# A change to a kernel

A Trainium2 kernel in raw Bass. Each change is traced through the code before it is run; then its result is given, and at the end why.

## The inputs

From the reference program:

~~~python
D_MODEL = 1024
BATCH = 1
SEQ = 1024
DEPTH = 1
DEC_BATCH = 8
DEC_SEQ = 8
PAST_LEN = 4096
PAGE_SIZE = 128
POOL_WINDOWS = (2, 4, 8, 16)
POOL_GROUPS = len(POOL_WINDOWS)
POOL_GROUP_DIM = D_MODEL // 8
POOL_DIM = POOL_GROUPS * POOL_GROUP_DIM
POOL_STATE = max(POOL_WINDOWS) - 1
N_HEADS = 8
QK_NOPE = 64
QK_ROPE = 32
QK_HEAD = QK_NOPE + QK_ROPE
V_HEAD = 64
Q_LORA = 384
KV_LORA = 256
ATTN_DIM = N_HEADS * V_HEAD
ROPE_THETA = 10000.0
SCALE = QK_HEAD ** -0.5
Q_BLOCK = 128
NEG = -1e30
N_BRANCH = 2
OFF_KV = Q_LORA
OFF_KR = OFF_KV + KV_LORA
OFF_POOL = OFF_KR + QK_ROPE
OFF_GATE = OFF_POOL + POOL_DIM
IN_COLS = OFF_GATE + N_BRANCH * D_MODEL
PEER_HEADS = 8
PEER_NKEYS = 128
PEER_EXPERTS = PEER_NKEYS * PEER_NKEYS
PEER_QDIM = 256
PEER_HALF = PEER_QDIM // 2
PEER_TOPK = 16
PEER_BLOCK = 128
EPS = 1e-6
kernel_name = 'pool_mla_peer_hybrid_step'
~~~

The reference program's inputs, by name, type and shape:

~~~text
x_prompt: float32 [1, 1024, 1024]
x_sample: float32 [8, 8, 1024]
cache_ckv: float32 [1, 320, 128, 256]
cache_krope: float32 [1, 320, 128, 32]
state_pool: float32 [1, 8, 15, 512]
page_table: int32 [8, 32]
norm1_w: float32 [1, 1024]
w_in: float32 [1, 1024, 3232]
q_lat_norm_w: float32 [1, 384]
w_q_up: float32 [1, 384, 8, 96]
kv_lat_norm_w: float32 [1, 256]
w_uk: float32 [1, 256, 8, 64]
w_uv: float32 [1, 256, 8, 64]
q_norm_w: float32 [1, 96]
k_norm_w: float32 [1, 96]
w_attn_br: float32 [1, 512, 1024]
pool_lin_w: float32 [1, 4, 128, 128]
pool_scale: float32 [1, 512]
w_pool_br: float32 [1, 512, 1024]
w_out: float32 [1, 1024, 1024]
norm2_w: float32 [1, 1024]
peer_w_q: float32 [1, 1024, 2048]
peer_keys: float32 [1, 8, 2, 128, 128]
peer_u: float32 [1, 16384, 1024]
peer_v: float32 [1, 16384, 1024]
~~~

## The kernel

This version passes the check below. Parts that the changes do not touch are left out, as marked.

~~~python
from contextlib import ExitStack
import concourse.bass as bass
from concourse import mybir
F32 = mybir.dt.float32
U32 = mybir.dt.uint32
I32 = mybir.dt.int32
ALU = mybir.AluOpType
ACT = mybir.ActivationFunctionType
AX = mybir.AxisListType.X
ds = bass.ds
D, SEQ, DB, DQ = 1024, 1024, 8, 8
P = 128
KD = D // P
NS = DB * DQ
TOK = SEQ + NS
PT = SEQ // P
H, DN, DR, DH = 8, 64, 32, 96
QL, KL = 384, 256
G, STATE = 4, 15
PAD = 16
PAGE, NPAGES, NPHYS = 128, 32, 320
GP = 4
NK, TOPK = 128, 16
GROUPS = NPAGES // GP
PGW = KL + 1 + DR
NEXP = NK * NK
ROUTES = PT * H + H // 2
NU = ROUTES * TOPK
NEG = -1e30
LOWEST = -3.0e38
EPS = 1e-6
RING = 8
VRING = 11
DIAGS = 3
# ... lines 35 to 41 stand in the diff
    def at(self, word, parts, *dims):
        n = 1
        for d in dims:
            n *= d
        v = self.tensor[0:parts, word:word + n]
        if len(dims) == 2:
            return v.rearrange("p (a b) -> p a b", a=dims[0])
        if len(dims) == 3:
            return v.rearrange("p (a b c) -> p a b c", a=dims[0], b=dims[1])
        return v
def need(eng, sem, value):
    if value > 0:
        eng.wait_ge(sem, value)
GROUPS_OF = (2, 3, 3)
CONSTS = [("ident", P), ("ones", P), ("causal", P), ("page_mask", NS), ("iota16", TOPK), ("w1", KD), ("wq_lat", 3),
# ... lines 57 to 67 left out
def build(nc, I, O):
    with ExitStack() as ctx:
        ar = Arena(ctx.enter_context(nc.sbuf_tensor("arena", [P, TOP], F32)))
        const = ctx.enter_context(nc.sbuf_tensor("const", [P, CONST_COLS], F32))
        C, col = {}, 0
# ... lines 73 to 76 left out
        for name, shape in (("new_rows", [NS, KL + DR]), ("s_dram", [ROUTES, P, 2 * NK]), ("h_dram", [TOK, D]), ("xn2_dram", [TOK, D]),
                            ("xns_dram", [P, KD, NS]), ("zls_dram", [P, G, NS]), ("qls_dram", [P, 2, H * NS]), ("qrs_dram", [DR, H * NS]),
                            ("kn_dram", [H * DN, SEQ]), ("kr_dram", [H * DR, SEQ]), ("vv_dram", [SEQ, H * DN])):
            env[name] = nc.dram_tensor(name, shape, F32, kind="Internal").ap()
        sem = lambda n: ctx.enter_context(nc.semaphore(n))
        ps = ctx.enter_context(nc.psum_tensor("ps", [P, 8, 512], F32))
# ... lines 83 to 96 left out
        after = groups[1:] + [None]
# ... lines 98 to 123 left out
            main = Main("PE", pe, ex.tensor(pe))
# ... lines 125 to 155 left out
class Main:
    def __init__(self, name, eng, program):
        self.name, self.eng, self.program, self.at = name, eng, program, 0
    def to(self, slot):
        while self.at < slot:
            next(self.program)
            self.at += 1
        return self.eng
# ... lines 164 to 166 left out
class Now:
    def __init__(self, eng):
        self.eng = eng
    def to(self, slot):
        return self.eng
# ... lines 172 to 181 left out
    def at(self, name, part=0.0):
# ... lines 183 to 185 left out
    def after(self, name, more=0):
# ... lines 187 to 191 left out
class Group:
    def __init__(self, i, tile0, tiles, base, rate):
        self.i, self.tile0, self.tiles, self.base = i, tile0, tiles, base
        self.T, self.first, self.last = tiles * P, i == 0, tile0 + tiles == PT
# ... lines 196 to 239 left out
        for t in range(tiles):
            p.piece(f"tp{t}", 2.1, 2 if t == 0 else 0.5)
# ... lines 242 to 244 left out
        self.at, self.after = p.at, p.after
# ... lines 246 to 249 left out
class Prompt:
    def __init__(self, env, r0, extra, sem, ps, rt, ex, groups):
        self.nc, self.I, self.O, self.C, self.env, self.ps, self.rt, self.ex, self.groups = (
            env["nc"], env["I"], env["O"], env["C"], env, ps, rt, ex, groups)
# ... lines 254 to 264 left out
        self.wukT, self.qlat0, self.qrope0 = take(H, KL), take(2, H * NS), take(H * NS)
        self.us, self.uspart = take(G, DB * (STATE + DQ)), [take(DB, STATE + DQ) for _ in range(2)]
        self.rows, self.zls = take(KL + DR), take(G, NS)
# ... lines 268 to 281 left out
        (self.s_done, self.max_done, self.exp_done, self.t_done, self.t_out, self.pv_done, self.o_out, self.at_done, self.at_out) = (
            sem("c_" + n) for n in ("s", "max", "exp", "t", "t_out", "pv", "o_out", "at", "at_out"))
# ... lines 284 to 286 left out
        (self.h_done, self.h_out, self.root2_done, self.xn2_done, self.tp_done, self.tp_out, self.rows_stored) = (
            sem("f_" + n) for n in ("h", "h_out", "root2", "xn2", "tp", "tp_out", "rows"))
# ... lines 289 to 305 left out
    def slot(self, s):
# ... lines 307 to 390 left out
    def v_need(self, par, tile):
        return 16 * ((tile + 1 - par) // 2)
# ... lines 393 to 407 left out
        sp = main.to(0 if g.first else self.groups[g.i - 1].at("s1"))
        I, cols = self.I, self.cols(g)
# ... lines 410 to 428 left out
    def load_item(self, sp, g, j):
        I = self.I
        src = (I["w_front"][j] if j < 11 else I["w_uk"] if j == 11 else I["w_uv"] if j == 12 else I["w_qu"][j - 13] if j < 17 else I["pool_lin"])
        width = 1024 if j < 13 else 768 if j < 17 else 512
        sp.dma_start(self.slot(j % 3)[:, 0:width], src).then_inc(self.w_in[j % 3], 16)
# ... lines 434 to 441 left out
        sp = main.to(g.after("k3"))
        sp.wait_ge(self.up_done, 10 * g.i + 4)
        self.load_item(sp, g, 14)
    def keep(self, main, g):
        O, T = self.O, g.T
        sp = main.to(g.after("k3"))
# ... lines 448 to 450 left out
        sp.dma_start(O["kropeT"][:, self.cols(g)], self.krT(g)[0:DR, 0:T]).then_inc(self.out_stored, 16)
        if g.first:
            sp.dma_start(O["ckvT"][:, :, SEQ:SEQ + NS], self.cT(g)[:, :, T:]).then_inc(self.out_stored, 16)
            sp.dma_start(O["kropeT"][:, SEQ:SEQ + NS], self.krT(g)[0:DR, T:]).then_inc(self.out_stored, 16)
# ... lines 455 to 459 left out
        sp = main.to(g.after(f"v{g.tiles - 1}"))
        sp.wait_ge(self.v_done, g.tile0 + g.tiles)
        self.load_item(sp, g, 15)
        for s in range(6):
            sp = main.to(g.after(f"sk{s}", 1))
            sp.wait_ge(self.head_out, 12 * g.i + 1 + s)
            dst = self.env["kn_dram"][s * P:(s + 1) * P, self.cols(g)] if s < 4 else self.env["kr_dram"][(s - 4) * P:(s - 3) * P, self.cols(g)]
            sp.dma_start(dst, self.k_out6(g)[:, s, 0:g.T]).then_inc(self.k_stored, 16)
# ... lines 468 to 475 left out
        sp = main.to(g.after("q5"))
# ... lines 477 to 482 left out
    def load_key(self, sp, g, h):
        n, kT = (g.tile0 + g.tiles) * P, self.kT(h % 2)
        sp.dma_start(kT[0:DN, 0:n], self.env["kn_dram"][h * DN:(h + 1) * DN, 0:n]).then_inc(self.kT_in[h % 2], 16)
        sp.dma_start(kT[64:96, 0:n], self.env["kr_dram"][h * DR:(h + 1) * DR, 0:n]).then_inc(self.kT_in[h % 2], 16)
    def load_keys(self, main, g):
        sp = main.to(g.after("lin3", 1))
# ... lines 489 to 491 left out
        for par in range(2):
            sp.wait_ge(self.v_stored[par], self.v_need(par, tiles))
# ... lines 494 to 518 left out
        I, last = self.I, len(g.units) - 1
# ... lines 520 to 544 left out
        I, last = self.I, len(g.units) - 1
# ... lines 546 to 548 left out
        sp = main.to(g.after(f"a{last - 2}"))
        sp.wait_ge(self.s_done, g.unit0 + last + 1)
        sp.dma_start(self.m_ring(0), I["w_merge"][0]).then_inc(self.m_in[0], 16)
        sp = main.to(g.after("a_end"))
# ... lines 553 to 560 left out
        sp = main.to(g.after("branch6"))
# ... lines 562 to 564 left out
        sp = main.to(g.after("gate7"))
# ... lines 566 to 568 left out
        sp = main.to(g.after("branch7"))
# ... lines 570 to 573 left out
    def keep_rows(self, main, g):
        env = self.env
        for t in range(g.tiles):
            tile = g.tile0 + t
            dst = slice(tile * P, (tile + 1) * P)
            sp = main.to(g.at(f"tp{t}"))
            sp.wait_ge(self.h_out, tile + 1)
            sp.dma_start(env["h_dram"][dst, :], self.x_row(t)).then_inc(self.rows_stored, 16)
            sp.wait_ge(self.xn2_done, tile + 1)
            sp.dma_start(env["xn2_dram"][dst, :], self.xn2(t)).then_inc(self.rows_stored, 16)
# ... lines 584 to 588 left out
        sp = main.to(g.at("s0"))
# ... lines 590 to 592 left out
    def store_scores(self, sp, g, x):
# ... lines 594 to 597 left out
        for q in range(4):
            dst = by_unit[g.tile0 + lo:g.tile0 + hi, 4 * m + q, 32 * i:32 * i + 32, :].rearrange("t p c -> p t c")
            src = self.score_rows(g, x % 2)[32 * q:32 * q + 32, 0:hi - lo]
            sp.dma_start(dst, src.rearrange("p t s k -> p t (s k)")).then_inc(self.stored[x % 2], 16)
    def keep_first(self, main, g, following):
        sp, env = main.to(0), self.env
        for t in range(g.tiles):
            dst = slice(t * P, (t + 1) * P)
            sp.wait_ge(self.h_out, t + 1)
            sp.dma_start(env["h_dram"][dst, :], self.x_row(t)).then_inc(self.rows_stored, 16)
            sp.wait_ge(self.xn2_done, t + 1)
            sp.dma_start(env["xn2_dram"][dst, :], self.xn2(t)).then_inc(self.rows_stored, 16)
# ... lines 610 to 639 left out
        sp = main.to(g.after("s_end", 1))
# ... lines 641 to 675 left out
    def pe_project(self, main, g):
        t, ps, i, N = self.nc.tensor, self.ps, g.i, g.N
# ... lines 678 to 681 left out
        need(pe, self.k_out, g.sets0)
# ... lines 683 to 741 left out
    def pe_heads(self, main, g):
        t, ps, i, N, T = self.nc.tensor, self.ps, g.i, g.N, g.T
# ... lines 744 to 775 left out
        if g.first:
# ... lines 777 to 779 left out
            t.transpose(ps[0:NS, 5, KL:KL + DR], self.krT(g)[0:DR, T:T + NS], self.C["ident"][0:DR, 0:DR]).then_inc(self.sample_done, 1)
# ... lines 781 to 804 left out
        for c in range(G):
# ... lines 806 to 814 left out
            t.matmul(ps[:, 2 + c % 2, 0:N], self.slot(2)[:, c * P:(c + 1) * P], self.uP(g)[:, c, PAD:PAD + N], start=True, stop=True).then_inc(self.lin_done, 1)
# ... lines 816 to 827 left out
    def pe_attention(self, main, g):
        t, ps, i = self.nc.tensor, self.ps, g.i
# ... lines 830 to 848 left out
        def transposed(pe, u, part):
# ... lines 850 to 852 left out
            if before:
                pe.wait_ge(self.t_out, before)
# ... lines 855 to 858 left out
        def weighed(pe, u, part):
            h, q = g.units[u]
            blocks = g.tile0 + q + 1
            pe.wait_ge(self.t_out, self.rounds_before[i, u] + part + 1)
# ... lines 863 to 918 left out
        t, ps, i, T = self.nc.tensor, self.ps, g.i, g.T
# ... lines 920 to 941 left out
        t, ps = self.nc.tensor, self.ps
# ... lines 943 to 947 left out
        t, ps, mixed = self.nc.tensor, self.ps, self.mixed(g)
# ... lines 949 to 964 left out
        t, ps, i, mixed = self.nc.tensor, self.ps, g.i, self.mixed(g)
# ... lines 966 to 982 left out
    def pe_scores(self, main, g):
        t, ps = self.nc.tensor, self.ps
        xn2T = self.xn2T(g)
        def keys(pe, e):
            j, lo, hi = g.steps[e]
            n = g.sets0 + e
            pe.wait_ge(self.q_out, n + 1)
            if e >= 2:
                pe.wait_ge(self.k_out, n - 1)
            for q in range(lo, hi):
                last = t.matmul(ps[:, self.key_bank(g, e), q * P:(q + 1) * P], self.qb(g, e % 2)[:, q * P:(q + 1) * P], self.p_item(g, j)[:, 8, :],
                                start=True, stop=True)
            last.then_inc(self.k_done, 1)
# ... lines 996 to 1025 left out
    def act_project(self, main, g):
        s, ps, i, N = self.nc.scalar, self.ps, g.i, g.N
# ... lines 1028 to 1031 left out
        for half in range(2):
            if half:
                act.wait_ge(self.ss_done, 4 * i + 1)
            s.activation(sq[:, :, :], xnT[:, 4 * half:4 * half + 4, :], ACT.Square).then_inc(self.sq_done, 1)
# ... lines 1036 to 1040 left out
        for j in range(9):
# ... lines 1042 to 1044 left out
            if j < 3:
# ... lines 1046 to 1048 left out
                s.activation(qlat[:, j, :], bank, ACT.Copy).then_inc(self.chunk_out, 1)
            elif j < 5:
# ... lines 1051 to 1055 left out
                s.activation(cT[:, j - 3, :], bank, ACT.Copy).then_inc(self.chunk_out, 1)
            else:
                s.activation(uP[:, j - 5, PAD:], bank, ACT.Copy).then_inc(self.chunk_out, 1)
            if j == 4:
                s.activation(self.rr(g, 1), ps[:, 5, 0:N], ACT.Sqrt, bias=self.C["eps"], scale=1.0 / QL).then_inc(self.std_done, 1)
            if j == 7:
                act.wait_ge(self.ss_done, 4 * i + 4)
                act.wait_ge(self.xn_done, KD * i + KD)
                s.activation(self.rr(g, 0), ps[:, 4, 0:N], ACT.Sqrt, bias=self.C["eps"], scale=1.0 / KL).then_inc(self.std_done, 1)
    def act_heads(self, main, g):
        s, ps, i, N, T = self.nc.scalar, self.ps, g.i, g.N, g.T
        sq, raw = self.sq(g), self.raw(g)
        def square(act, u, src, rows=P):
            if u == 0:
                act.wait_ge(self.ss_done, 4 * i + 4)
            elif u >= 2:
                act.wait_ge(self.picked, 11 * i + u - 1)
            s.activation(sq[0:rows, u % 2, :], src, ACT.Square).then_inc(self.squared, 1)
        for u in range(4):
# ... lines 1075 to 1077 left out
            s.activation(raw[:, u, :], bank, ACT.Copy).then_inc(self.up_out, 1)
# ... lines 1079 to 1084 left out
        for n in range(g.tiles):
# ... lines 1086 to 1088 left out
            s.activation(self.v_stage(tile % 2), ps[:, 2 + n % 2, :], ACT.Copy).then_inc(self.v_out, 1)
        if g.first:
            act.wait_ge(self.sample_done, 1)
            s.activation(self.rows[0:NS, 0:KL], ps[0:NS, 5, 0:KL], ACT.Copy).then_inc(self.sample_out, 1)
            s.activation(self.rows[0:NS, KL:KL + DR], ps[0:NS, 5, KL:KL + DR], ACT.Copy).then_inc(self.sample_out, 1)
        for u in range(4):
# ... lines 1095 to 1099 left out
            s.activation(raw[:, u, :], bank, ACT.Copy).then_inc(self.up_out, 1)
# ... lines 1101 to 1107 left out
        for c in range(G):
# ... lines 1109 to 1112 left out
            s.activation(self.zl(g)[:, c, :], ps[:, 2 + c % 2, 0:N], ACT.Copy, scale=self.C["half_scale"][:, c:c + 1]).then_inc(self.zl_done, 1)
        if g.first:
            self.early_tanh(act, g, 0)
            s.drain()
            s.activation(self.zls, self.zl(g)[:, :, T:], ACT.Copy).then_inc(self.sample_out, 1)
            self.early_tanh(act, g, 1)
            act.wait_ge(self.sample_done, 2)
            for k in range(2):
                for h in range(H):
                    last = s.activation(by_batch(self.qlat0[:, k, :], h), ps[:, 2 + k, h * NS:(h + 1) * NS].rearrange("p (b q) -> p b q", b=DB), ACT.Copy)
            last.then_inc(self.sample_out, 1)
            for h in range(H):
                last = s.activation(by_batch(self.qrope0, h)[64:96], self.qT(g)[64:96, h, T:].rearrange("p (b q) -> p b q", b=DB), ACT.Copy)
            last.then_inc(self.sample_out, 1)
    def act_attention(self, main, g):
        s, ps, i = self.nc.scalar, self.ps, g.i
        st, n = self.stats(), len(g.units)
        def exps(u):
# ... lines 1131 to 1133 left out
            need(act, self.o_out, g.unit0 + u - 3 if u >= 4 else 0)
# ... lines 1135 to 1138 left out
        def copied(u, part):
# ... lines 1140 to 1142 left out
            need(act, self.pv_done, g.unit0 + u)
            s.activation(self.prT()[:, lo:hi], ps[:, 6, 0:hi - lo], ACT.Copy).then_inc(self.t_out, 1)
# ... lines 1145 to 1160 left out
        for q in range(g.tiles):
            act = main.to(g.after(f"at{q}"))
            act.wait_ge(self.at_done, g.tile0 + q + 1)
            s.activation(self.attnT(g)[:, :, q * P:(q + 1) * P], ps[:, 2 + q % 2, :].rearrange("p (k t) -> p k t", k=4), ACT.Copy,
# ... lines 1165 to 1172 left out
        s, ps, i, T = self.nc.scalar, self.ps, g.i, g.T
# ... lines 1174 to 1179 left out
    def square_rows(self, act, g, q):
        s, st, tile = self.nc.scalar, self.stats(), g.tile0 + q
        act.wait_ge(self.h_out, tile + 1)
        s.activation(self.xn2(q), self.x_row(q), ACT.Square, accum_out=st[:, 8 + q:9 + q])
        s.drain()
        s.activation(st[:, 12 + q:13 + q], st[:, 8 + q:9 + q], ACT.Sqrt, bias=self.C["eps"], scale=1.0 / D).then_inc(self.root2_done, 1)
    def copy_rows(self, act, g, q):
        act.wait_ge(self.tp_done, g.tile0 + q + 1)
        self.nc.scalar.activation(self.xn2T(g)[:, :, q * P:(q + 1) * P], self.ps[:, 2 + 2 * q:4 + 2 * q, :].rearrange("p a (b c) -> p (a b) c", b=4),
                                  ACT.Copy).then_inc(self.tp_out, 1)
    def act_out(self, main, g):
# ... lines 1191 to 1198 left out
        for q in range(g.tiles):
            self.copy_rows(main.to(g.after(f"tp{q}")), g, q)
    def act_scores(self, main, g):
        s, ps = self.nc.scalar, self.ps
        for e, (j, lo, hi) in enumerate(g.steps):
# ... lines 1204 to 1210 left out
            s.activation(self.qb(g, e % 2)[:, lo * P:hi * P], ps[:, 2 + e % 2, lo * P:hi * P], ACT.Copy).then_inc(self.q_out, 1)
# ... lines 1212 to 1228 left out
        v, ps, i, N = self.nc.vector, self.ps, g.i, g.N
# ... lines 1230 to 1264 left out
        v, ps, i, N = self.nc.vector, self.ps, g.i, g.N
# ... lines 1266 to 1302 left out
    def windows(self, main, g):
        v, i, T, uP, us4, C = self.nc.vector, g.i, g.T, self.uP(g), self.us4, self.C
# ... lines 1305 to 1316 left out
        for c in range(G):
            dve = main.to(g.at(f"q{c}"))
            src, ssrc = uP[:, c, 0:PAD + T], us4[c]
            for lv in range(c + 1):
                lo, sh = (2 << lv) - 1, 1 << lv
                dst, sdst = self.part(step % 2)[:, 0:PAD + T], self.uspart[step % 2]
                v.tensor_tensor(dst[:, lo:], src[:, lo:], src[:, lo - sh:PAD + T - sh], ALU.add)
# ... lines 1324 to 1327 left out
                src, ssrc = dst, sdst
            width = 2 << c
            if g.first:
                zs = uP[:, c, PAD + T:].rearrange("p (b q) -> p b q", b=DB)
                v.scalar_tensor_tensor(out=zs, in0=ssrc[:, :, STATE:], scalar=1.0 / width, in1=us4[c][:, :, STATE:], op0=ALU.mult, op1=ALU.subtract)
                v.tensor_tensor(src[:, PAD:2 * PAD], src[:, PAD:2 * PAD], C["invcnt"][:, c * PAD:(c + 1) * PAD], ALU.mult)
                v.drain()
                v.tensor_tensor(uP[:, c, PAD:2 * PAD], src[:, PAD:2 * PAD], uP[:, c, PAD:2 * PAD], ALU.subtract)
            lo = 2 * PAD if g.first else PAD
            v.scalar_tensor_tensor(out=uP[:, c, lo:PAD + T], in0=src[:, lo:], scalar=1.0 / width, in1=uP[:, c, lo:PAD + T],
                                   op0=ALU.mult, op1=ALU.subtract)
            v.drain().then_inc(self.z_done, 1)
    def dve_attention(self, main, g):
        v, ps, st, n = self.nc.vector, self.ps, self.stats(), len(g.units)
        def maxima(u):
            dve.wait_ge(self.s_done, g.unit0 + u + 1)
            width = (g.tile0 + g.units[u][1] + 1) * P
            S = ps[:, 2 + 2 * (u % 2):4 + 2 * (u % 2), :].rearrange("p a b -> p (a b)")
            v.tensor_tensor(S[:, width - P:width], S[:, width - P:width], self.C["causal"], ALU.add)
            v.drain()
            v.tensor_reduce(out=st[:, u % 2:u % 2 + 1], in_=S[:, 0:width], axis=AX, op=ALU.max, negate=True).then_inc(self.max_done, 1)
# ... lines 1349 to 1355 left out
        maxima(0)
        maxima(1)
        for u in range(n):
# ... lines 1359 to 1361 left out
            if u + 2 < n:
                dve = main.to(g.at(f"a{u}", 0.7) + 1)
                maxima(u + 2)
# ... lines 1365 to 1371 left out
        v, ps, i, T = self.nc.vector, self.ps, g.i, g.T
# ... lines 1373 to 1394 left out
    def dve_out(self, main, g):
# ... lines 1396 to 1402 left out
        for q in range(g.tiles):
            self.norm_rows(main.to(g.at(f"tp{q}")), g, q)
    def dve_scores(self, main, g):
        v, ps, rt = self.nc.vector, self.ps, self.rt
        for e, (j, lo, hi) in enumerate(g.steps):
# ... lines 1408 to 1421 left out
            elif e == 0:
# ... lines 1423 to 1429 left out
class Route:
    def __init__(self, env, sem):
        self.nc, self.C, self.ids, self.gates, ar = env["nc"], env["C"], env["ids"], env["gates"], env["ar"]
# ... lines 1433 to 1449 left out
    def load(self, sp, u):
        need(sp, self.s_used, u)
        sp.dma_start(self.s.rearrange("p a b -> p (a b)"), self.scores[u]).then_inc(self.s_in, 16)
    def softmax(self, act, u):
        act.wait_ge(self.b_done, u + 1)
        need(act, self.done, u)
# ... lines 1456 to 1514 left out
class Experts:
    XBUF = 5
    def __init__(self, env, sem, ps, rt):
        self.nc, self.I, self.O, self.C, self.env, self.rt, ar = env["nc"], env["I"], env["O"], env["C"], env, rt, env["ar"]
# ... lines 1519 to 1543 left out
        self.v_count, at, self.tile_counts = [], [0] * 4, []
# ... lines 1545 to 1561 left out
    def gather(self, ring, slot, col, table, done):
        self.nc.gpsimd.indirect_dma_start(out=ring[:, slot, :], out_offset=None, in_=self.I[table],
                                          in_offset=bass.IndirectOffsetOnAxis(ap=self.ids[:, col:col + 1], axis=0)).then_inc(done[slot], 16)
# ... lines 1565 to 1568 left out
    def pool(self, pool):
        for k in range(SLOTS):
            if k < NU:
# ... lines 1572 to 1580 left out
                need(pool, self.u_used, k - RING + 1)
# ... lines 1582 to 1587 left out
    def sync(self, sp):
        for k in range(SLOTS):
# ... lines 1590 to 1592 left out
            if r == 80 and t < PT:
                rows = P if t + 1 < PT else NS
                need(sp, self.stored, 16 * t)
                sp.dma_start(self.rows[0:rows], self.env["xn2_dram"][(t + 1) * P:(t + 1) * P + rows, :]).then_inc(self.xt_in, 16)
            t, r = divmod(k - LAG, 128)
            if 0 <= t <= PT and r == (112 if t < PT else 40):
                rows = P if t < PT else NS
                sp.wait_ge(self.x_set, min(4 * t + 4, 4 * PT - 2))
                need(sp, self.stored, 16 * t)
# ... lines 1602 to 1613 left out
    def tensor(self, pe):
        for k in range(SLOTS):
            q = k - LAG
            if q >= 0 and (q + 1) % self.width(q) == 0:
# ... lines 1618 to 1621 left out
                if r == w - 1:
                    need(pe, self.collected, t)
# ... lines 1624 to 1632 left out
    def replicate(self, act, jg):
# ... lines 1634 to 1638 left out
        for i in range(4):
            last = self.nc.scalar.activation(self.xrep[jg % self.XBUF][32 * i:32 * i + 32, :], self.rows[32 * j:32 * j + 32, :], ACT.Copy)
# ... lines 1641 to 1724 left out
class Pages:
    PPB = NPAGES + 1
    def __init__(self, env, w, sem, ps, first):
        self.nc, self.I, self.C, self.env, self.first, ar = env["nc"], env["I"], env["C"], env, first, env["ar"]
# ... lines 1729 to 1734 left out
            return ar.at(w - n, parts, *dims)
        self.pages, self.new_page, self.wuk = [take(P, GP, PGW) for _ in range(3)], take(P, PGW), take(P, 2, 512)
        self.cTp, self.sqp = take(P, 2, KL + P), take(P, 2, 512)
        self.krsq, self.sskr, self.ssn, self.rk = take(P, GP + 1, DR), take(P, GP + 1), take(P, GP + 1, H), take(P, GP + 1, H)
        self.scs, self.pmax = [take(P, GP + 1, NS) for _ in range(2)], take(P, NS)
        small = take(NS, 8)
        self.m, self.mnew, self.negm, self.corr, self.gmax, self.rl = (small[:, j:j + 1] for j in range(6))
        self.diag, self.acc, self.lat = take(NS, NS), take(NS, KL + 1), take(NS, KL)
        self.qlat, self.qropes = take(P, 2, H * NS), [take(P, GP, NS) for _ in range(2)]
        self.table, self.ropes = take(1, DB * NPAGES).bitcast(I32), take(P, GP * DR)
# ... lines 1745 to 1753 stand in the diff
        self.page_in = [sem(f"d_page_in{par}") for par in range(3)]
        (self.t_done, self.t_out, self.key_done, self.s_done, self.ksq_done, self.ks_done, self.kr_sq, self.norm_in, self.norm_root,
         self.scaled, self.pm_done, self.pmT_done, self.m_done, self.corr_done, self.mb_done, self.shift_done, self.exp_done,
         self.pv_done, self.acc_out, self.lat_done, self.latT_done, self.latT_out) = (sem("d_" + n) for n in (
             "t_done", "t_out", "key", "s", "ksq", "ks", "kr_sq", "norm_in", "norm_root", "scaled", "pm", "pmT", "m", "corr",
             "mb", "sub", "exp", "pv", "acc_out", "lat", "latT", "latT_out"))
    def group(self, gi):
        b, g = divmod(gi, GROUPS)
        return b, g, gi % 3, GP + (g == GROUPS - 1), b * Pages.PPB + g * GP, self.first + gi * PAGE_SLOTS
    def load_first(self, sp):
        sp.dma_start(self.table, self.I["page_table"]).then_inc(self.loaded, 16)
        sp.dma_start(self.wuk, self.I["w_uk"]).then_inc(self.loaded, 16)
# ... lines 1766 to 1769 left out
    def load_rope(self, sp, b, done):
        for j in range(GP):
            sp.dma_start(self.qropes[b % 2][j * DR:(j + 1) * DR, j, :], self.env["qrs_dram"][:, b * NS:(b + 1) * NS]).then_inc(done, 16)
    def load_new(self, sp, b):
        need(sp, self.pv_done, b * GROUPS)
        rows = self.env["new_rows"]
        sp.dma_start(self.new_page[0:DQ, 1:PGW], rows[b * DQ:b * DQ + DQ, :]).then_inc(self.new_in, 16)
        if b + 1 < DB:
            self.load_rope(sp, b + 1, self.new_in)
    def load_group(self, sp, gi):
        par = gi % 3
        need(sp, self.pv_done, gi - 2)
        for j in range(GP):
            page = sp.value_load(self.table[0:1, gi * GP + j:gi * GP + j + 1], min_val=0, max_val=NPHYS - 1)
            sp.dma_start(self.pages[par][:, j, 1:PGW], self.I["cache"][ds(page, 1)].rearrange("a p c -> (a p) c")).then_inc(self.page_in[par], 16)
    def sync(self, main):
        sp = main.to(self.first - 6)
        self.load_first(sp)
        self.load_new(sp, 0)
        for gi in range(3):
            self.load_group(sp, gi)
        for gi in range(1, DB * GROUPS):
            b, g, par, n, at, slot = self.group(gi)
            sp = main.to(slot + PAGE_SLOTS + 1)
            if gi + 2 < DB * GROUPS:
# ... lines 1795 to 1797 left out
    def clear(self, main, prompt):
# ... lines 1799 to 1802 left out
        g.memset(self.new_page, 0.0)
        g.drain()
        g.memset(self.new_page[:, 0:1], 1.0)
        for s in range(2):
            g.memset(self.qropes[s], 0.0)
        for par in range(3):
            for j in range(GP):
                g.memset(self.pages[par][:, j, 0:1], 1.0)
        g.drain().then_inc(self.zeroed, 1)
    def source(self, j, par):
# ... lines 1813 to 1832 stand in the diff
            need(pe, self.shift_done, gi - 1)
        out = self.small_ps[gi % 2][:, j * NS:(j + 1) * NS]
        for k in range(2):
            last = t.matmul(out, self.cTp[:, j % 2, k * P:(k + 1) * P], self.qlat[:, k, b * NS:b * NS + NS], start=j + k == 0, stop=False)
        if j == GP - 1:
            if b:
                pe.wait_ge(self.new_in, 16 * (1 + GP) * b)
            last = t.matmul(self.small_ps[gi % 2][:, 0:GP * NS], self.cTp[:, 1, KL:KL + P], self.qropes[b % 2].rearrange("p a c -> p (a c)"), start=False, stop=n == GP)
        elif j == GP:
            last = t.matmul(out, self.cTp[0:DR, 0, KL:KL + P], self.qropes[b % 2][0:DR, 0, :], start=False, stop=True)
# ... lines 1843 to 1848 stand in the diff
        self.nc.tensor.matmul(self.spread[gi % 2], self.C["ones"][0:NS, :], self.diag, start=True, stop=True).then_inc(self.mb_done, 1)
    def weigh(self, pe, n, gi, par):
        pe.wait_ge(self.exp_done, gi + 1)
        need(pe, self.acc_out, gi)
        for j in range(n):
            last = self.nc.tensor.matmul(self.acc_ps[0:NS, 0:KL + 1], self.scs[gi % 2][:, j, :], self.source(j, par)[:, 0:KL + 1], start=j == 0, stop=j == n - 1)
        last.then_inc(self.pv_done, 1)
    def group_arrived(self, pe, gi, b, n, par):
# ... lines 1857 to 1867 stand in the diff
        last = DB * GROUPS
        for gi in range(last + 2):
            b, g, par, n, at, slot = self.group(gi)
            pe = main.to(slot)
            if gi < last:
                self.group_arrived(pe, gi, b, n, par)
# ... lines 1874 to 1910 stand in the diff
            self.nc.scalar.activation(self.krsq[:, GP, :], self.new_page[:, KL + 1:PGW], ACT.Square)
        self.nc.scalar.activation(self.krsq[:, 0:GP, :], self.pages[par][:, :, KL + 1:PGW], ACT.Square)
        self.nc.scalar.drain().then_inc(self.kr_sq, 1)
    def root(self, act, n, gi):
        act.wait_ge(self.norm_in, gi + 1)
        self.nc.scalar.activation(self.rk[:, 0:n, :], self.rk[:, 0:n, :], ACT.Sqrt, bias=self.C["eps"], scale=1.0 / DH).then_inc(self.norm_root, 1)
    def correct(self, act, gi):
        act.wait_ge(self.m_done, gi + 1)
        self.nc.scalar.activation(self.corr, self.m, ACT.Exp, bias=self.negm).then_inc(self.corr_done, 1)
    def exponentials(self, act, n, gi):
# ... lines 1921 to 1931 stand in the diff
        for gi in range(last + 2):
            b, g, par, n, at, slot = self.group(gi)
            act = main.to(slot)
            if gi < last:
# ... lines 1936 to 1953 stand in the diff
        v.memset(self.m, NEG)
        v.memset(self.acc, 0.0)
        v.drain()
    def key_norm(self, dve, j, at):
        dve.wait_ge(self.ksq_done, at + j + 1)
        self.nc.vector.tensor_reduce(out=self.ssn[:, j, :], in_=self.sqp[:, j % 2, :].rearrange("p (h d) -> p h d", h=H), axis=AX,
                                     op=ALU.add).then_inc(self.ks_done, 1)
    def norm_sum(self, dve, n, gi):
        v = self.nc.vector
        dve.wait_ge(self.kr_sq, gi + 1)
# ... lines 1964 to 1967 left out
    def scale(self, dve, n, at, gi):
# ... lines 1969 to 1975 left out
        v.tensor_tensor(sc[:, 0:n, :].rearrange("p a (h q) -> p (a h) q", h=H),
                        self.small_ps[gi % 2][:, 0:n * NS].rearrange("p (a q) -> p a q", q=DQ), rkb, ALU.mult).then_inc(self.scaled, 1)
# ... lines 1978 to 1982 left out
    def new_maximum(self, dve, gi):
# ... lines 1984 to 1989 left out
        v.tensor_scalar(self.diag, self.C["ident"][0:NS, 0:NS], self.mnew, None, ALU.mult)
# ... lines 1991 to 1996 left out
    def accumulate(self, dve, gi):
# ... lines 1998 to 2001 left out
        v.scalar_tensor_tensor(out=self.acc, in0=self.acc, scalar=self.corr, in1=self.acc_ps[0:NS, 0:KL + 1], op0=ALU.mult,
                               op1=ALU.add).then_inc(self.acc_out, 1)
        v.drain()
    def divide(self, dve, b):
# ... lines 2006 to 2008 left out
        need(dve, self.latT_done, b)
        v.tensor_scalar(self.lat, self.acc[:, 1:KL + 1], self.rl, None, ALU.mult).then_inc(self.lat_done, 1)
# ... lines 2011 to 2013 left out
    def vector(self, main):
        main.to(self.first)
        self.start_batch()
        last = DB * GROUPS
        for gi in range(last + 2):
            b, g, par, n, at, slot = self.group(gi)
            dve = main.to(slot + 1)
            if 1 <= gi <= last:
                self.scale(dve, self.group(gi - 1)[3], self.group(gi - 1)[4], gi - 1)
            if gi >= 2:
                self.accumulate(dve, gi - 2)
# ... lines 2025 to 2034 stand in the diff
                    if j == n - 1:
                        self.norm_sum(dve, n, gi)
class Sample:
    def __init__(self, env, w, over, sem, ps, pg, pr):
        self.nc, self.I, self.C, self.env, self.pg, ar = env["nc"], env["I"], env["C"], env, pg, env["ar"]
        def take(*dims):
            nonlocal w
            n = 1
            for d in dims:
# ... lines 2044 to 2062 left out
        self.AT = pg.group(DB * GROUPS + 1)[5] + 6
        self.ps = ps
        self.uv_in, self.x_in, self.wout_in = sem("s_uv_in"), sem("s_x_in"), sem("s_wout_in")
        self.res_in, self.p_in = sem("s_res_in"), [sem(f"s_p_in{s}") for s in range(2)]
        (self.uv_done, self.at_out, self.h_done, self.h_out, self.std_done, self.xn_done, self.t_done, self.t_out) = (
             sem("s_" + n) for n in ("uv", "at_out", "h", "h_out", "std", "xn", "t", "t_out"))
# ... lines 2069 to 2072 left out
        self.m0, self.w0, self.s0, self.stored0, self.rows0 = KD * n, 64 * (n + 1), steps_before(n), 16 * steps_before(n), 32 * PT
    def last_store(self):
        return self.AT + 19 + 4 * KD + 4 * H + 1
    def sync(self, main):
        env = self.env
        sp = main.to(self.AT - 12)
# ... lines 2079 to 2082 left out
        sp = main.to(self.AT)
        sp.wait_ge(self.pg.latT_out, DB)
# ... lines 2085 to 2093 left out
        sp = main.to(self.AT + 6 + 4 * KD - 4)
# ... lines 2095 to 2097 left out
        sp = main.to(self.AT + 6 + 4 * KD + 10)
# ... lines 2099 to 2102 left out
        for h in range(H):
            sp = main.to(self.AT + 19 + 4 * KD + 4 * h + 4)
            if h + 1 < H:
                for s in range(2):
                    sp.wait_ge(self.k_done, self.s0 + 2 * h + s + 1)
                    sp.dma_start(self.pring[s], self.I["w_peer"][2 * h + 2 + s]).then_inc(self.p_in[s], 16)
            sp.wait_ge(self.k_out, self.s0 + h + 1)
# ... lines 2110 to 2115 left out
    def tensor(self, main):
        t, ps = self.nc.tensor, self.ps
        pe = main.to(self.AT + 1)
        pe.wait_ge(self.uv_in, 16)
        pe.wait_ge(self.pg.latT_out, DB)
# ... lines 2121 to 2128 left out
        for d in range(KD):
# ... lines 2130 to 2139 left out
            for a, src in enumerate((self.attnT, self.zls)):
                for k in range(4):
                    last = t.matmul(branch[:, a * NS:(a + 1) * NS], ring[:, 16 + 4 * a + k, :], src[:, k, 0:NS], start=k == 0, stop=k == 3)
# ... lines 2143 to 2152 left out
        for k in range(KD):
            last = t.transpose(ps[:, 4, k * NS:(k + 1) * NS], self.xn[0:NS, k * P:(k + 1) * P], self.C["ident"][0:NS, 0:NS])
        last.then_inc(self.t_done, 1)
        pe.wait_ge(self.t_out, 1)
        for h in range(H):
            for s in range(2):
                pe = main.to(self.AT + 19 + 4 * KD + 4 * h + 2 * s)
                pe.wait_ge(self.p_in[s], 16 * (h + 1))
                if h:
                    pe.wait_ge(self.q_out, self.s0 + 2 * h + s - 1)
# ... lines 2163 to 2166 left out
                pe.wait_ge(self.q_out, self.s0 + 2 * h + s + 1)
                if h >= 2:
                    pe.wait_ge(self.k_out, self.s0 + h - 1)
                t.matmul(ps[0:NS, 2 + h % 2, s * P:(s + 1) * P], self.qb[:, s, :], self.pring[s][:, 8, :], start=True, stop=True).then_inc(self.k_done, 1)
    def scalar(self, main):
        s, ps = self.nc.scalar, self.ps
        act = main.to(self.AT + 2)
        act.wait_ge(self.uv_done, H)
        s.activation(self.attnT, ps[:, 6, 0:4 * NS].rearrange("p (a b) -> p a b", a=4), ACT.Copy, scale=0.5).then_inc(self.at_out, 1)
# ... lines 2176 to 2183 left out
        s.activation(self.xn[0:NS], self.x[0:NS], ACT.Square, accum_out=self.st[0:NS, 0:1])
# ... lines 2185 to 2188 left out
        s.activation(self.xn2T.rearrange("p a b -> p (a b)"), ps[:, 4, :], ACT.Copy).then_inc(self.t_out, 1)
        for h in range(H):
            for i in range(2):
                act = main.to(self.AT + 19 + 4 * KD + 4 * h + 2 * i + 1)
                act.wait_ge(self.q_done, self.s0 + 2 * h + i + 1)
                if h:
                    act.wait_ge(self.k_done, self.s0 + 2 * h + i - 1)
                s.activation(self.qb[:, i, :], ps[:, 6 + i, 0:NS], ACT.Copy).then_inc(self.q_out, 1)
    def vector(self, main):
        v, ps = self.nc.vector, self.ps
# ... lines 2199 to 2215 left out
        for h in range(H):
            dve = main.to(self.AT + 19 + 4 * KD + 4 * h + 4)
            dve.wait_ge(self.k_done, self.s0 + 2 * h + 2)
# ... lines 2219 to 2221 left out
_OUTS = {"y_prompt": (SEQ, D), "y_sample": (NS, D), "ckvT": (P, 2, TOK), "kropeT": (DR, TOK),
         "poolT": (P, G, STATE), "poolsT": (P, G, DB, STATE)}
def constants():
    import numpy as np
    ident = np.eye(P, dtype=np.float32)
# ... lines 2227 to 2233 left out
    half = DR // 2
# ... lines 2235 to 2239 left out
    return dict(ident=ident, causal=causal, page_mask=page_mask, iota16=np.tile(np.arange(TOPK), (P, 1)),
                invcnt=np.tile(inv.reshape(1, -1), (P, 1)), stack=np.tile(np.eye(32), (4, 1)),
                pick_pair=np.arange(14)[None, :] == 6 + np.arange(P)[:, None] // DN,
                pick_quad=np.arange(12)[None, :] == 4 + np.arange(P)[:, None] // DR), cos, sin
def kernel(**inp):
# ... lines 2245 to 2247 left out
    A = {k: np.asarray(v) for k, v in inp.items()}
# ... lines 2249 to 2255 left out
    o_kr, o_pool, o_gate = QL + KL, QL + KL + DR, QL + KL + DR + G * P
    swap = np.r_[DR // 2:DR, 0:DR // 2]
# ... lines 2258 to 2265 left out
    spread = np.stack([np.arange(H)[:, None] == 2 * s + pairs[None, :] for s in range(4)]
                      + [np.arange(H)[:, None] == 4 * c + np.arange(P)[None, :] // DR for c in range(2)], axis=1)
# ... lines 2268 to 2276 left out
    keys = A["peer_keys"][0].reshape(2 * H, NK, P).transpose(0, 2, 1)
    peer_w = np.stack([np.concatenate([chunked(A["peer_w_q"][0][:, j * P:(j + 1) * P]), keys[j][:, None, :]], axis=1) for j in range(2 * H)])
    arrays = {
# ... lines 2280 to 2282 left out
        "w_uk": chunked(A["w_uk"][0].reshape(KL, H * DN)).reshape(P, 1024), "w_ukT": A["w_uk"][0].transpose(2, 1, 0),
        "w_uv": chunked(A["w_uv"][0].reshape(KL, H * DN)).reshape(P, 1024), "pool_lin": A["pool_lin_w"][0].transpose(1, 0, 2).reshape(P, G * P),
# ... lines 2285 to 2299 left out
    ckv = got["ckvT"].transpose(2, 1, 0).reshape(TOK, KL)
    kro = got["kropeT"].T
    return (got["y_prompt"].reshape(1, SEQ, D), got["y_sample"].reshape(DB, DQ, D),
            ckv[0:SEQ].reshape(1, 1, SEQ, KL), kro[0:SEQ].reshape(1, 1, SEQ, DR),
            got["poolT"].transpose(2, 1, 0).reshape(1, 1, STATE, G * P),
            ckv[SEQ:SEQ + NS].reshape(1, DB, DQ, KL), kro[SEQ:SEQ + NS].reshape(1, DB, DQ, DR),
            got["poolsT"].transpose(2, 3, 1, 0).reshape(1, DB, STATE, G * P))
~~~

## The check

Each version is built for the chip and then run in the instruction-level simulator with its race detector on. The run must end, and the outputs must be finite and agree with the reference within bounds. A version can fail by a data race, a semaphore race, a deadlock, NaN or inf, wrong values, a read of memory that it has not written, or a refusal by the build. The simulator fills memory that was never written with NaN and refuses most reads of bytes that still belong to an earlier tile.

## Change 1, to the kernel above

~~~diff
--- before.py
+++ after.py
@@ -35,7 +35,7 @@
 LAG = 20
 SLOTS = NU + LAG
 PAGE_SLOTS = 7
-KEY_AT = (1, 2, 3, 5, 6)
+KEY_AT = (2, 3, 4, 5, 6)
 class Arena:
     def __init__(self, tensor):
         self.tensor = tensor
@@ -1745,9 +1745,11 @@
         self.over = w
         self.latT = take(P, 2, H * NS)
         self.end = w
-        self.tp, self.key, self.acc_ps = (ps[:, 2 + j, :] for j in range(3))
-        self.small_ps = [ps[:, 5 + j, :] for j in range(2)]
+        self.tps, self.keys_ps = [ps[:, 2, KL * x:KL * x + KL] for x in range(2)], [ps[:, b, :] for b in (3, 7)]
+        self.acc_ps, self.small_ps = ps[:, 4, :], [ps[:, 5 + j, :] for j in range(2)]
+        self.ropeT = self.acc_ps[:, KL + NS:KL + NS + P]
         s0 = (GP + 1) * NS
+        self.latT_ps = [sp[:, s0:s0 + 2 * NS] for sp in self.small_ps]
         self.maxT, self.spread = [sp[0:NS, s0:s0 + P] for sp in self.small_ps], [sp[:, s0 + P:s0 + P + NS] for sp in self.small_ps]
         assert s0 + P + NS <= 512
         self.loaded, self.new_in, self.zeroed = sem("d_loaded"), sem("d_new_in"), sem("d_zeroed")
@@ -1813,20 +1815,21 @@
         return self.pages[par][:, j, :] if j < GP else self.new_page
     def transposes(self, pe, j, at, par):
         t, src = self.nc.tensor, self.source(j, par)
-        need(pe, self.t_out, at + j)
+        tp = self.tps[(at + j) % 2]
+        need(pe, self.t_out, at + j - (1 if j != 1 else 0))
         for k in range(2):
-            last = t.transpose(self.tp[:, k * P:(k + 1) * P], src[:, 1 + k * P:1 + (k + 1) * P], self.C["ident"])
+            last = t.transpose(tp[:, k * P:(k + 1) * P], src[:, 1 + k * P:1 + (k + 1) * P], self.C["ident"])
         if j == 1:
-            last = t.transpose(self.tp[:, KL:KL + P], self.ropes, self.C["ident"])
+            last = t.transpose(self.ropeT, self.ropes, self.C["ident"])
         elif j == GP:
-            last = t.transpose(self.tp[0:DR, KL:KL + P], src[:, KL + 1:PGW], self.C["ident"])
+            last = t.transpose(self.ropeT[0:DR], src[:, KL + 1:PGW], self.C["ident"])
         last.then_inc(self.t_done, 1)
     def keys(self, pe, j, n, at, gi, b):
         t = self.nc.tensor
         pe.wait_ge(self.t_out, at + j + 1)
-        need(pe, self.ksq_done, at + j)
+        need(pe, self.ksq_done, at + j - 1)
         for k in range(2):
-            last = t.matmul(self.key, self.cTp[:, j % 2, k * P:(k + 1) * P], self.wuk[:, k, :], start=k == 0, stop=k == 1)
+            last = t.matmul(self.keys_ps[(at + j) % 2], self.cTp[:, j % 2, k * P:(k + 1) * P], self.wuk[:, k, :], start=k == 0, stop=k == 1)
         last.then_inc(self.key_done, 1)
         if j == 0:
             need(pe, self.scaled, gi - 1)
@@ -1843,6 +1846,7 @@
         last.then_inc(self.s_done, 1)
     def maxima(self, pe, gi):
         pe.wait_ge(self.pm_done, gi + 1)
+        need(pe, self.latT_out, (gi - 2) // GROUPS)
         self.nc.tensor.transpose(self.maxT[gi % 2], self.pmax, self.C["ident"]).then_inc(self.pmT_done, 1)
     def spread_maxima(self, pe, gi):
         pe.wait_ge(self.m_done, gi + 1)
@@ -1857,11 +1861,10 @@
         pe.wait_ge(self.page_in[par], (gi // 3 + 1) * 16 * GP)
         if n > GP:
             pe.wait_ge(self.new_in, 16 * (1 + GP) * min(b + 1, DB - 1) + (16 if b == DB - 1 else 0))
-    def result(self, pe, b):
-        need(pe, self.latT_out, b)
+    def result(self, pe, b, gi):
         pe.wait_ge(self.lat_done, b + 1)
         for k in range(2):
-            last = self.nc.tensor.transpose(self.acc_ps[:, 320 + k * NS:320 + (k + 1) * NS], self.lat[:, k * P:(k + 1) * P], self.C["ident"][0:NS, 0:NS])
+            last = self.nc.tensor.transpose(self.latT_ps[(gi - 1) % 2][:, k * NS:(k + 1) * NS], self.lat[:, k * P:(k + 1) * P], self.C["ident"][0:NS, 0:NS])
         last.then_inc(self.latT_done, 1)
     def tensor(self, main):
         main.to(self.first).wait_ge(self.loaded, 48 + 16 * GP)
@@ -1874,37 +1877,38 @@
                 self.transposes(pe, 0, at, par)
             if gi >= 2:
                 self.weigh(pe, self.group(gi - 2)[3], gi - 2, (gi - 2) % 3)
-            for j in range(5):
-                if j == 3:
-                    pe = main.to(slot + 4)
+            for r in range(1, PAGE_SLOTS):
+                pe = main.to(slot + r)
+                if r == 2 and 1 <= gi <= last:
+                    self.maxima(pe, gi - 1)
+                if r == 4:
                     if 1 <= gi <= last:
                         self.spread_maxima(pe, gi - 1)
                     if b and g == 1:
-                        self.result(pe, b - 1)
-                pe = main.to(slot + KEY_AT[j])
-                if 1 <= gi <= last and j == 1:
-                    self.maxima(pe, gi - 1)
-                if gi < last and j < n:
-                    if j + 1 < n:
-                        self.transposes(pe, j + 1, at, par)
-                    self.keys(pe, j, n, at, gi, b)
+                        self.result(pe, b - 1, gi)
+                if gi < last and r < n:
+                    self.transposes(pe, r, at, par)
+                if gi < last and 0 <= r - 2 < n:
+                    self.keys(pe, r - 2, n, at, gi, b)
     def copy_page(self, act, j, at, par):
         s = self.nc.scalar
         act.wait_ge(self.t_done, at + j + 1)
         need(act, self.s_done, at + j - 1)
-        wide = KL + P if j == 1 else KL
-        last = s.activation(self.cTp[:, j % 2, 0:wide], self.tp[:, 0:wide], ACT.Copy)
+        last = s.activation(self.cTp[:, j % 2, 0:KL], self.tps[(at + j) % 2], ACT.Copy)
         if j == 0:
             s.activation(self.ropes.rearrange("p (a c) -> p a c", a=GP), self.pages[par][:, :, KL + 1:PGW], ACT.Copy)
             last = s.drain()
+        elif j == 1:
+            s.activation(self.cTp[:, 1, KL:], self.ropeT, ACT.Copy)
+            last = s.drain()
         elif j == GP:
-            s.activation(self.cTp[0:DR, 0, KL:], self.tp[0:DR, KL:KL + P], ACT.Copy)
+            s.activation(self.cTp[0:DR, 0, KL:], self.ropeT[0:DR], ACT.Copy)
             last = s.drain()
         last.then_inc(self.t_out, 1)
     def square(self, act, j, at):
         act.wait_ge(self.key_done, at + j + 1)
         need(act, self.ks_done, at + j - 1)
-        self.nc.scalar.activation(self.sqp[:, j % 2, :], self.key, ACT.Square).then_inc(self.ksq_done, 1)
+        self.nc.scalar.activation(self.sqp[:, j % 2, :], self.keys_ps[(at + j) % 2], ACT.Square).then_inc(self.ksq_done, 1)
     def square_rope(self, act, n, gi, par):
         need(act, self.norm_in, gi)
         if n > GP:
@@ -1921,11 +1925,11 @@
         act.wait_ge(self.shift_done, gi + 1)
         sc = self.scs[gi % 2][:, 0:n, :]
         self.nc.scalar.activation(sc, sc, ACT.Exp).then_inc(self.exp_done, 1)
-    def copy_result(self, act, b):
+    def copy_result(self, act, b, gi):
         act.wait_ge(self.latT_done, b + 1)
         for k in range(2):
             dst = self.latT[:, k, :].rearrange("p (h t) -> p h t", h=H)[:, :, b * DQ:b * DQ + DQ]
-            self.nc.scalar.activation(dst, self.acc_ps[:, 320 + k * NS:320 + (k + 1) * NS].rearrange("p (h q) -> p h q", h=H), ACT.Copy)
+            self.nc.scalar.activation(dst, self.latT_ps[(gi - 1) % 2][:, k * NS:(k + 1) * NS].rearrange("p (h q) -> p h q", h=H), ACT.Copy)
         self.nc.scalar.drain().then_inc(self.latT_out, 1)
     def scalar(self, main):
         last = DB * GROUPS
@@ -1936,18 +1940,18 @@
                 self.copy_page(act, 0, at, par)
             if 1 <= gi <= last:
                 self.root(act, self.group(gi - 1)[3], gi - 1)
-            for j in range(5):
-                act = main.to(slot + KEY_AT[j])
-                if gi < last and j < n and j + 1 < n:
-                    self.copy_page(act, j + 1, at, par)
-                if b and g == 1 and j == 3:
-                    self.copy_result(act, b - 1)
-                if 1 <= gi <= last and j == 4:
+            for r in range(1, PAGE_SLOTS):
+                act = main.to(slot + r)
+                if gi < last and r < n:
+                    self.copy_page(act, r, at, par)
+                if b and g == 1 and r == 5:
+                    self.copy_result(act, b - 1, gi)
+                if 1 <= gi <= last and r == 6:
                     self.correct(act, gi - 1)
                     self.exponentials(act, self.group(gi - 1)[3], gi - 1)
-                if gi < last and j < n:
-                    self.square(act, j, at)
-                    if j == n - 1:
+                if gi < last and 0 <= r - 2 < n:
+                    self.square(act, r - 2, at)
+                    if r - 2 == n - 1:
                         self.square_rope(act, n, gi, par)
     def start_batch(self):
         v = self.nc.vector
@@ -2025,10 +2029,10 @@
                 if self.group(gi - 2)[3] > GP:
                     self.divide(dve, self.group(gi - 2)[0])
             for j in range(5):
-                if 1 <= gi <= last and j == 3:
+                if 1 <= gi <= last and j == 2:
                     self.subtract(main.to(slot + 5), self.group(gi - 1)[3], gi - 1)
                 dve = main.to(slot + KEY_AT[j] + 1)
-                if 1 <= gi <= last and j == 1:
+                if 1 <= gi <= last and j == 0:
                     self.new_maximum(dve, gi - 1)
                 if gi < last and j < n:
                     self.key_norm(dve, j, at)
~~~

### Trace

1. The diff, hunk by hunk.
- `KEY_AT` becomes `(2, 3, 4, 5, 6)`; it now places only the VectorE steps.
- `Pages.__init__`: `tps[0]` is bank 2, columns 0:256, and `tps[1]` is bank 2, columns 256:512. `keys_ps` is banks 3 and 7. `acc_ps` stays bank 4, `small_ps` banks 5 and 6. `ropeT` is bank 4, columns 320:448. `latT_ps` is columns 320:448 of banks 5 and 6, over `maxT`.
- `transposes`: output alternates on `(at + j) % 2`; the `t_out` wait drops by one except for `j == 1`; rope transposes go to `ropeT`.
- `keys`: the `ksq_done` wait drops by one; the output bank alternates.
- `maxima`: new wait on `latT_out`.
- `result`: the `latT_out` wait goes; output moves to `latT_ps[(gi - 1) % 2]`.
- `tensor`: per slot `r`, `transposes(r)` then `keys(r - 2)`.
- `copy_page`, `square`, `copy_result`: read the new PSUM views.
- `scalar`: per slot `r`, `copy_page(r)` then `square(r - 2)`.
- `vector`: `new_maximum` at `j == 0`, `subtract` at `j == 2`.

2. Shapes. `KL + NS = 320` and `320 + 128 = 448 <= 512` for `ropeT`; `s0 = 320` and `s0 + 2 * NS = 448` for `latT_ps`. All transposes write fp32 inside one bank, and ScalarE may read PSUM. These operands are legal.

3. New order for `gi = 0` (`at = 0`, `n = 4`, `par = 0`). T is `transposes`, K `keys`, C `copy_page`, Sq `square`.
- TensorE: slot 0 T0; r=1 T1; r=2 T2, K0; r=3 T3, K1; r=4 K2; r=5 K3.
- ScalarE: slot 0 C0; r=1 C1; r=2 C2, Sq0; r=3 C3, Sq1; r=4 Sq2; r=5 Sq3, `square_rope`.

4. Can these waits form a cycle? The candidates are `need(act, self.s_done, at + j - 1)` in C and `need(pe, self.ksq_done, at + j - 1)` in K.
- C2 needs `t_done >= 3` and `s_done >= 1`. T2 and K0 give these; K0 needs `t_out >= 1` from C0. Met.
- T3 needs `t_out >= 2` (C1). K1 needs `t_out >= 2` and `ksq_done >= 0`. Met.
- C3 needs `s_done >= 2` (K1). K2 needs `t_out >= 3` (C2) and `ksq_done >= 1` (Sq0, behind C2). K3 needs `t_out >= 4` and `ksq_done >= 2` (Sq1, behind C3, needing `key_done >= 2`). Met.
- For `gi = 7` (`at = 28`, `n = 5`): T4 needs `t_out >= 31` (C2), C4 needs `s_done >= 31` (K2, at r=4 after T4), K4 at r=6 needs `t_out >= 33` and `ksq_done >= 31`. Met.
- Across groups, K0 at r=2 needs `scaled >= gi - 1` and `shift_done >= gi - 1`, both from VectorE's previous trip. `maxima(gi - 1)` needs `pm_done >= gi`; the lines that raise it are left out.
The printed waits give no cycle in the first group.

5. Does the relaxed wait keep TensorE out of bank 2 while ScalarE reads it? The lines are `need(pe, self.t_out, at + j - (1 if j != 1 else 0))` and `s.activation(self.cTp[:, j % 2, 0:KL], self.tps[(at + j) % 2], ACT.Copy)`.
- T0: wait value -1, skipped; writes columns 0:256. C0 reads them after `t_done >= 1`.
- T1: waits `t_out >= 1`, so C0 is complete; writes columns 256:512 and `ropeT`.
- C1: waits `t_done >= 2`, reads bank 2 columns 256:512 on all 128 partitions, then `ropeT`, drains, and raises `t_out` to 2.
- T2: waits `t_out >= 0 + 2 - 1 = 1`, which C0 already met. Between T1 and T2 the page program on TensorE has only `maxima`, skipped because `gi = 0`. T2 writes bank 2 columns 0:256 on all 128 partitions.
So the bytes T2 overwrites are safe, since C0 has finished with them. But T2 can issue straight behind T1, and the completion of T1 is the very event that starts C1.

6. Do disjoint columns make that legal? The Trainium skill, page "PSUM — Partial Sum Buffer", states that two engines on the same bank and quadrant at once raise `PSUM_COLLISION`, that a different address in the same bank and quadrant still collides, and that semaphores must guard by bank, not by address. `ps` has shape `[P, 8, 512]` in fp32, so index 2 is one 2 KiB bank and both `tps` halves lie in it across all four quadrants. The old line `need(pe, self.t_out, at + j)` held each transpose until the previous copy had finished. With it relaxed, T2's write and C1's read of bank 2 have no semaphore between them. The interleaved `Experts` program raises and waits on its own semaphores; its printed lines contain no wait on `d_t_out`.

7. The same gap recurs. T3 waits `t_out >= 2` and writes columns 256:512 while C2, which raises `t_out` to 3, reads columns 0:256. For `gi = 1` (`at = 4`), T0 waits `t_out >= 3`, but K3 of the previous group already waited `t_out >= 4`, so that one is closed. In the last group, `gi = 63` (`at = 7 * 33 + 28 = 259`), T3 waits `t_out >= 261` while C2 raises it to 262, and T4 waits 262 against C3 at 263. The fault is present in every group.

8. Bank 4. C1 reads `ropeT` on ScalarE. `accumulate(gi - 2)` reads `acc_ps[0:NS, 0:KL + 1]` on VectorE in the same slot window. From `gi = 2` these share quadrants 0 and 1 of bank 4, and T1 writes `ropeT` there with no wait on `acc_out`. The waits of `accumulate` are left out. On the printed lines this is a second possible bank conflict, later than step 5. In `gi = 7`, T4 writes `ropeT[0:DR]` after `t_out >= 31`, which covers C1 at 30.

9. Banks 3 and 7. K at index `at + j` waits `ksq_done >= at + j - 1`, which is the square of index `at + j - 2`, the previous reader of that same bank. The alternation closes this one by whole banks. Whether another program uses bank 7 during the page slots lies in lines left out.

10. `latT_ps`. `result(b - 1, gi)` runs at `g == 1`, for example `gi = 9`, in bank 5, after `spread_maxima(8)`, which waits `m_done >= 9`, so `maxT[0]` has been read. The next `maxima` on bank 5 is `maxima(10)`, which waits `latT_out >= 1`, so the bytes are protected. K0 of `gi = 10` writes other columns of bank 5 without that wait, but it waits `t_out` from C0 of group 10, and ScalarE issues that after `copy_result` and its drain. VectorE's `subtract` reading `spread` in bank 5 against `result` and `copy_result` is a further possible conflict; its waits are left out.

11. `cTp[:, j % 2]`: C(j) waits `s_done >= at + j - 1`, raised by the last matmul of K(j - 2), the previous reader of that half. Matmuls complete in program order, so the half is free.

12. Weighing. The first fault reached is step 5: in group 0, T2's write to bank 2 and C1's read of bank 2 are unordered on every schedule, and they are released by the same event. The bank 4 and bank 5 conflicts come later and depend partly on omitted waits. No deadlock or illegal operand appears in the printed lines. The forecast is a data race in the form of a PSUM bank conflict on bank 2.

Verdict before the run: it fails with a data race (chance of passing: 7 in 100).

### Result

The version failed with a data race.

~~~text
PsumBankConflict: PSUM bank conflict (core 0): Activation READ(ps) and the earlier PE WRITE(ps) both use PSUM bank 2, partitions 0-31, and nothing orders them: the earlier instruction is PE instruction #3418 and engine Activation is only synchronized with PE instructions through #3416.
Prior Instruction I-22593 :  PE Matmult out=[dt.float32@ps_set+1152:[[4096, 128], [1, 128]]] in=[dt.float32@const_set:[[614, 128], [1, 128]], dt.float32@arena_set+27923:[[52400, 128], [1, 128]]] start_tensor_calc=True stop_tensor_calc=True is_transpose=True tile_size=(128, 128) tile_position=(0, 0)  update:S[d_t_done]++1
Current Instruction I-14837 : ACT Activation wait:S[d_t_done]>=2 out=[dt.float32@arena_set+32381:[[52400, 128], [1, 256]]] in=[dt.float32@ps_set+1280:[[4096, 128], [1, 256]], 0, 1, 0] func=ActivationFunctionType.Copy 
~~~

## Trying a fix

Step 5 found it: PE #3418 is T2's second transpose (ps+1152); the Activation waiting `d_t_done>=2` is C1 (ps+1280). Restore the full `t_out` wait. Steps 8 and 10 name sibling bank faults: move rope to bank 2; hold `result` for `subtract`.

~~~diff
--- before.py
+++ after.py
@@ -1748,5 +1748,4 @@
         self.tps, self.keys_ps = [ps[:, 2, KL * x:KL * x + KL] for x in range(2)], [ps[:, b, :] for b in (3, 7)]
         self.acc_ps, self.small_ps = ps[:, 4, :], [ps[:, 5 + j, :] for j in range(2)]
-        self.ropeT = self.acc_ps[:, KL + NS:KL + NS + P]
         s0 = (GP + 1) * NS
         self.latT_ps = [sp[:, s0:s0 + 2 * NS] for sp in self.small_ps]
@@ -1816,12 +1815,12 @@
     def transposes(self, pe, j, at, par):
         t, src = self.nc.tensor, self.source(j, par)
-        tp = self.tps[(at + j) % 2]
-        need(pe, self.t_out, at + j - (1 if j != 1 else 0))
+        tp, spare = self.tps[(at + j) % 2], self.tps[(at + j + 1) % 2]
+        need(pe, self.t_out, at + j)
         for k in range(2):
             last = t.transpose(tp[:, k * P:(k + 1) * P], src[:, 1 + k * P:1 + (k + 1) * P], self.C["ident"])
         if j == 1:
-            last = t.transpose(self.ropeT, self.ropes, self.C["ident"])
+            last = t.transpose(spare[:, 0:P], self.ropes, self.C["ident"])
         elif j == GP:
-            last = t.transpose(self.ropeT[0:DR], src[:, KL + 1:PGW], self.C["ident"])
+            last = t.transpose(spare[0:DR, 0:P], src[:, KL + 1:PGW], self.C["ident"])
         last.then_inc(self.t_done, 1)
     def keys(self, pe, j, n, at, gi, b):
@@ -1864,4 +1863,5 @@
     def result(self, pe, b, gi):
         pe.wait_ge(self.lat_done, b + 1)
+        pe.wait_ge(self.shift_done, min(gi, DB * GROUPS))
         for k in range(2):
             last = self.nc.tensor.transpose(self.latT_ps[(gi - 1) % 2][:, k * NS:(k + 1) * NS], self.lat[:, k * P:(k + 1) * P], self.C["ident"][0:NS, 0:NS])
@@ -1885,6 +1885,6 @@
                     if 1 <= gi <= last:
                         self.spread_maxima(pe, gi - 1)
-                    if b and g == 1:
-                        self.result(pe, b - 1, gi)
+                if b and g == 1 and r == 6:
+                    self.result(pe, b - 1, gi)
                 if gi < last and r < n:
                     self.transposes(pe, r, at, par)
@@ -1895,4 +1895,5 @@
         act.wait_ge(self.t_done, at + j + 1)
         need(act, self.s_done, at + j - 1)
+        spare = self.tps[(at + j + 1) % 2]
         last = s.activation(self.cTp[:, j % 2, 0:KL], self.tps[(at + j) % 2], ACT.Copy)
         if j == 0:
@@ -1900,8 +1901,8 @@
             last = s.drain()
         elif j == 1:
-            s.activation(self.cTp[:, 1, KL:], self.ropeT, ACT.Copy)
+            s.activation(self.cTp[:, 1, KL:], spare[:, 0:P], ACT.Copy)
             last = s.drain()
         elif j == GP:
-            s.activation(self.cTp[0:DR, 0, KL:], self.ropeT[0:DR], ACT.Copy)
+            s.activation(self.cTp[0:DR, 0, KL:], spare[0:DR, 0:P], ACT.Copy)
             last = s.drain()
         last.then_inc(self.t_out, 1)
@@ -1945,5 +1946,5 @@
                 if gi < last and r < n:
                     self.copy_page(act, r, at, par)
-                if b and g == 1 and r == 5:
+                if b and g == 1 and r == 6:
                     self.copy_result(act, b - 1, gi)
                 if 1 <= gi <= last and r == 6:
~~~

Each transpose now follows the previous copy, so bank 2 has one user at a time and its other half can hold the rope block. Bank 4 is left to `weigh` and `accumulate`. `result` and `copy_result` move to r=6, behind `subtract`; `min` caps the count at 64, so the last trip cannot hang. The remaining risk is omitted waits, chiefly whether bank 7 is free of earlier readers. Chance of passing: 77 in 100.

The patched version passed the check.

The run confirms that the patched order passes; it was not run on a chip. The full `t_out` wait cures the fault but gives up the overlap of transpose and copy that two `tps` buffers offered; separate banks for `tps` could keep it, but the printed lines do not show that a further bank is free. "sibling bank faults" is too strong: steps 8 and 10 give possible conflicts. Those mends rest on left-out lines of `accumulate` and `subtract`, and no run tested them alone.

## Why change 1 failed

The deciding rule is on the Trainium skill page "PSUM — Partial Sum Buffer": two engines may not use one bank and quadrant at once, even at different columns. Before the change, `need(pe, self.t_out, at + j)` held each transpose until the previous copy had ended. By that page a chip is harmed too: overlapping accesses raise `PSUM_COLLISION`, and colliding reads mostly return wrong data.

The trace in hindsight. Steps 5 and 6 decided it.

Step 11 is false at a batch start: "K(j - 2), the previous reader of that half". For `gi = 8` (`at = 33`), copy 0 waits `s_done >= 32`, raised by K3 of group 7. Half 0 was last read by K4, which raises 33. The `t_done >= 34` wait closes this, because that transpose follows K4 on TensorE.

The clause of step 12 that T2's write and C1's read "are released by the same event" is also false. T2 waits only for `t_out >= 1`, which C0 raises, and follows T1 in the queue; the completion of T1 releases C1 alone. The pair is unordered all the same.

Steps 4, 6, 8, 9 and 10 rested on left-out lines. The first result shows that none of them orders the reported pair. The bank 4 and bank 5 suspicions were never run by themselves: the first run stopped at bank 2, and the patched version changed those places together with the `t_out` wait. The patched version still alternates banks 3 and 7 for the keys, and the checker did not object to bank 7.

To carry over. When a change double-buffers a PSUM region and relaxes the producer's wait by one, check that the two buffers lie in different banks or quadrants. Disjoint columns of one bank and quadrant still need an order between the two engines' accesses; here the writer has to wait for the other engine's latest read.
